# A change to a kernel

A Trainium2 kernel in raw Bass. Each change is traced through the code before it is run; then its result is given, and at the end why.

## The inputs

From the reference program:

~~~python
D_MODEL = 1024
BATCH = 1
SEQ = 1024
DEPTH = 1
D_PLE = 256
GLA_HEADS = 4
GLA_DK = 64
GLA_DV = 128
GLA_KEY = GLA_HEADS * GLA_DK
GLA_VAL = GLA_HEADS * GLA_DV
GLA_GATE_RANK = 16
GLA_GATE_NORM = 16.0
GLA_CHUNK = 64
POOL_WINDOWS = (2, 4, 8, 16)
POOL_GROUPS = len(POOL_WINDOWS)
POOL_WIDTH = D_MODEL - GLA_VAL
POOL_GC = POOL_WIDTH // POOL_GROUPS
D_MIX = GLA_VAL + POOL_WIDTH
D_IN = 2 * GLA_KEY + 2 * GLA_VAL + GLA_GATE_RANK + POOL_WIDTH
D_FF = ((8 * D_MODEL + 3 * 256 - 1) // (3 * 256)) * 256
EPS = 1e-6
kernel_name = "hybrid_gla_multiscale_pool_block"
_drawn_inputs = setup_inputs
def setup_inputs(seed: int = 0) -> dict:
    key = jax.random.key(seed)
    ks = jax.random.split(key, 20)
    f32 = jnp.float32
    def nrm(k, shape, fan_in):
        return jax.random.normal(k, shape, f32) * (fan_in ** -0.5)
    def gain(k, shape):
        return 1.0 + 0.02 * jax.random.normal(k, shape, f32)
    return {
        "x": jax.random.normal(ks[0], (BATCH, SEQ, D_MODEL), f32),
        "p": jax.random.normal(ks[1], (DEPTH, BATCH, SEQ, D_PLE), f32),
        "ln_mix": gain(ks[2], (DEPTH, D_MODEL)),
        "w_in": nrm(ks[3], (DEPTH, D_MODEL, D_IN), D_MODEL),
        "w_gate_lr": nrm(ks[4], (DEPTH, GLA_GATE_RANK, GLA_KEY), GLA_GATE_RANK),
        "b_gate": 0.1 * jax.random.normal(ks[5], (DEPTH, GLA_KEY), f32),
        "gla_norm": gain(ks[6], (DEPTH, GLA_DV)),
        "w_pool": nrm(ks[7], (DEPTH, POOL_GROUPS, POOL_GC, POOL_GC), POOL_GC),
        "pool_scale": gain(ks[8], (DEPTH, POOL_WIDTH)),
        "w_out": nrm(ks[9], (DEPTH, D_MIX, D_MODEL), D_MIX),
        "ln_ffn": gain(ks[10], (DEPTH, D_MODEL)),
        "w_ffn_gate": nrm(ks[11], (DEPTH, D_MODEL, D_FF), D_MODEL),
        "w_ffn_up": nrm(ks[12], (DEPTH, D_MODEL, D_FF), D_MODEL),
        "w_ffn_down": nrm(ks[13], (DEPTH, D_FF, D_MODEL), D_FF),
        "ln_ple": gain(ks[14], (DEPTH, D_MODEL)),
        "w_ple_gate": nrm(ks[15], (DEPTH, D_MODEL, D_MODEL), D_MODEL),
        "w_ple_proj": nrm(ks[16], (DEPTH, D_PLE, D_MODEL), D_PLE),
        "ln_final": gain(ks[17], (D_MODEL,)),
    }
def setup_inputs(seed=0):
    import zlib
    import numpy as np
    out = dict(_drawn_inputs(seed))
    spreads = {}
    factors = {'ln_mix': 3.132,
     'b_gate': 3.434,
     'gla_norm': 66.372,
     'pool_scale': 59.291,
     'ln_ffn': 13.971,
     'ln_ple': 200.0,
     'ln_final': 23.755,
     'w_ple_gate': 24.136,
     'p': 8.0,
     'w_ple_proj': 8.0}
    for name, (base, spread) in spreads.items():
        noise = np.random.default_rng([zlib.crc32(name.encode()), seed]).standard_normal(out[name].shape)
        drawn = base * np.exp(spread * noise) if base else spread * noise
        out[name] = __import__('jax').numpy.asarray(drawn.astype(out[name].dtype))
    for name, factor in factors.items():
        out[name] = (out[name] * factor).astype(out[name].dtype)
    return out
~~~

## The kernel

This version passes the check below. Parts that the changes do not touch are left out, as marked.

~~~python
from contextlib import ExitStack
import concourse.bass as bass
from concourse import mybir
F32 = mybir.dt.float32
F32R = mybir.dt.float32r
U32 = mybir.dt.uint32
ALU = mybir.AluOpType
ACT = mybir.ActivationFunctionType
P = 128
T = 1024
D = 1024
KT = D // P
TC = 512
NC = T // TC
C = 128
NCH = T // C
HEADS, DK, DV = 4, 64, 128
KEY, VAL = HEADS * DK, HEADS * DV
KP = KEY // P
RANK = 16
PLE = 256
FF = 2816
BW = 256
BT = BW // P
WINDOWS = (2, 4, 8, 16)
NG = len(WINDOWS)
HK = KT // 2
EW = HK * P
RING = 6
EPS = 1e-6
LEVELS = (64, 32, 16, 8, 4, 2, 1)
NEAR = len(LEVELS) - 1
GROUPS = FF // BW
KB = 1024
# ... lines 35 to 56 left out
NORM_FILLS = 2 * NC
# ... lines 58 to 62 left out
def const_rows():
    import numpy as np
    ident = np.eye(P, dtype=np.float32)
# ... lines 66 to 75 left out
def hybrid_block(nc, x_t, p_t, gains_in, w_in, w_gate_lr, b_gate, w_pool, w_out, w_ffn_gate, w_ffn_up,
                 w_ffn_down, w_ple_gate, w_ple_proj, consts, out):
    ctx = ExitStack()
    with ctx:
        A0 = 2 * KB
        B0, H0, W0, S0 = A0 + 64 * KB, A0 + 128 * KB, A0 + 160 * KB, A0 + 208 * KB
        def at(name, shape, offset, dt=F32):
            return nc.alloc_sbuf_tensor_at(name, shape, dt, offset=offset)
# ... lines 84 to 87 left out
        def operand(name, offset):
            return at(name + "_hi", [P, HK, TC], offset, F32R), at(name + "_lo", [P, HK, TC], offset + 8 * KB, F32R)
        t2_hi, t2_lo = operand("t2", A0)
        t3_hi, t3_lo = operand("t3", A0 + 16 * KB)
        t4_hi, t4_lo = operand("t4", A0 + 32 * KB)
        f12 = at("f12", [P, HK, TC], A0 + 16 * KB)
# ... lines 94 to 99 stand in the diff
        g_raw = [at(f"g_raw{s}", [P, KT * BW], A0 + o * KB) for s, o in enumerate((0, 40))]
        g_hi = [at(f"g_hi{s}", [P, KT * BW], A0 + o * KB, F32R) for s, o in enumerate((8, 24))]
        g_lo = [at(f"g_lo{s}", [P, KT * BW], A0 + o * KB, F32R) for s, o in enumerate((16, 32))]
        z = at("z", [P, 16, T], B0)
        pre = at("pre", [P, NCH, KEY], B0 + 48 * KB)
# ... lines 105 to 112 left out
        t1_hi, t1_lo = operand("t1", B0)
        t1_raw = at("t1_raw", [P, HK, TC], B0 + 8 * KB)
        b11_hi, b11_lo = operand("b11", B0 + 16 * KB)
        b21_hi, b21_lo = operand("b21", B0 + 32 * KB)
        b22_hi, b22_lo = operand("b22", B0 + 48 * KB)
# ... lines 118 to 132 left out
        raw_a = at("raw_a", [P, HK, BW], W0 + 24 * KB)
        raw_b = at("raw_b", [P, HK, BW], W0 + 28 * KB)
        raw_d = at("raw_d", [P, BT, D // 2], W0 + 12 * KB)
        s1_sum = at("s1_sum", [P, HK, P], W0 + 32 * KB)
        c_s1 = at("c_s1", [P, TC], W0 + 16 * KB)
        c_s2 = at("c_s2", [P, TC], W0 + 18 * KB)
        c_s5 = at("c_s5", [P, TC], W0 + 46 * KB)
        up_c = at("up_c", [P, T], W0 + 20 * KB)
# ... lines 141 to 154 left out
        rms_all = sm("rms_all", [P, T])
        ident = sm("ident", [P, P])
        ones = sm("ones", [P, P])
# ... lines 158 to 160 left out
        stat = sm("stat", [P, 4, KT])
# ... lines 162 to 169 left out
        last = sm("last", [P, KP, NCH])
# ... lines 171 to 173 left out
        sums = sm("sums", [P, T])
        gate_c = at("gate_c", [P, BT, T], squares_at)
# ... lines 176 to 179 left out
        class Ring:
            def __init__(self, name, first):
                self.filled, self.drained, self.first = sem(name + "_filled"), sem(name + "_drained"), first
            def bank(self, n):
                return pb[self.first + n % 4]
            def claim(self, n):
                if not isinstance(n, int) or n >= 4:
                    nc.tensor.wait_ge(self.drained, n - 3)
        def u_in(b):
            return 6 + 4 * (b - 2)
# ... lines 190 to 200 stand in the diff
        a_landed, b_landed, d_landed = sem("a_landed"), sem("b_landed"), sem("d_landed")
        ent_hi, ent_lo, sum_done = sem("ent_hi"), sem("ent_lo"), sem("sum_done")
        prod_done, copy_done, c_done = sem("prod_done"), sem("copy_done"), sem("c_done")
        t1_diff, f12_ready, t_sum, t_hi, t_lo = sem("t1_diff"), sem("f12_ready"), sem("t_sum"), sem("t_hi"), sem("t_lo")
        gate_scaled, up_scaled = sem("gate_scaled"), sem("up_scaled")
# ... lines 206 to 216 left out
        root_ready, recip_ready, diag_ready = sem("root_ready"), sem("recip_ready"), sem("diag_ready")
# ... lines 218 to 227 left out
        f_hi_done, f_lo_done, f_sq, f_sum = sem("f_hi_done"), sem("f_lo_done"), sem("f_sq"), sem("f_sum")
        gate_silu, gu_ready, gu_hi_ready, gu_lo_ready = (
            sem("gate_silu"), sem("gu_ready"), sem("gu_hi_ready"), sem("gu_lo_ready"))
# ... lines 231 to 239 left out
        OUT_AT = {out_tile(n): n for n in range(16)}
        def pair_order(n, half):
            return 4 * (n // 2) + 2 * half + n % 2
        def ple_tile(n):
            return (n // NC, n % NC) if n < 12 else (6 + n % 2, (n - 12) // 2)
        def both(c):
# ... lines 246 to 257 stand in the diff
        N_C = 4 * 2 * GROUPS
        a11, a21 = raw_a[:, :, 0:P], raw_a[:, :, P:2 * P]
# ... lines 260 to 265 stand in the diff
            return raw_d[:, :, (j % 2) * BW:(j % 2 + 1) * BW]
        def down_weights(e):
            return r_hi[e % RING][:].rearrange("p (k n) -> p k n", k=BT), r_lo[e % RING][:].rearrange("p (k n) -> p k n", k=BT)
        def f_place(m, c):
            hi, lo = {(0, 0): (b11_hi, b11_lo), (0, 1): (t1_hi, t1_lo), (1, 0): (b21_hi, b21_lo),
# ... lines 271 to 273 left out
        def _(sp):
            def load(s, n, dst, src):
                if not (isinstance(n, int) and n == 0):
                    sp.wait_ge(w_lo_ready[s], n)
                sp.dma_start(dst, src).then_inc(w_landed[s], 16)
# ... lines 279 to 306 left out
            def residual(k):
                sp.dma_start(h[:, k, :], x_t[k]).then_inc(x_back[k], 16)
            sp.wait_ge(aux.filled, FILL["o", 7] + 1)
            for k in range(KT // 2):
                residual(k)
            sp.wait_ge(o_scaled, 8)
            sp.wait_ge(aux.filled, F_MIX_END)
# ... lines 314 to 317 left out
            def matrix_half(w, i, half, dst, landed, free):
                sp.wait_ge(*free)
                sp.dma_start(dst[:], w[i][:, half * HK * BW:(half + 1) * HK * BW].rearrange("p (k n) -> p k n", k=HK)
                             ).then_inc(landed, 16)
            def down_half(i, half, free):
                sp.wait_ge(*free)
                sp.dma_start(raw_d[:], w_ffn_down[i].rearrange("p (k n) -> p k n", k=BT)[:, :, half * (D // 2):(half + 1) * (D // 2)]
# ... lines 325 to 339 stand in the diff
                sp.dma_start(g_raw[b % 2][:], w_ple_gate[b]).then_inc(g_landed[b % 2], 16)
            def proj_load(b):
                sp.dma_start(pp_raw[:], w_ple_proj[b]).then_inc(pp_landed, 16)
            sp.wait_ge(prod_done, N_PROD)
            gate_load(0)
            gate_load(1)
            sp.wait_ge(ent_lo, END + 4)
            sp.dma_start(p_raw[:], p_t.rearrange("k p t -> p k t")).then_inc(p_landed, 16)
            proj_load(0)
            for b in range(1, 4):
                if b < 3:
                    sp.wait_ge(g_lo_ready[(b + 1) % 2], 1)
                    gate_load(b + 1)
                sp.wait_ge(pp_lo_ready, b)
                proj_load(b)
            for c, normed in enumerate((y_first, y_second)):
                for k in range(KT):
                    sp.wait_ge(normed, k + 1)
                    sp.dma_start(out[k][:, both(c)], h[:, k, both(c)]).then_inc(out_stored, 16)
            sp.wait_ge(out_stored, 16 * NC * KT)
        @block.gpsimd
        def _(pool):
# ... lines 362 to 375 left out
            def windowed(g):
# ... lines 377 to 380 left out
                for d in range(g + 1):
                    sh, dst = 1 << d, window[:, d % 2, :]
# ... lines 383 to 410 left out
            for c in range(NC):
                pool.wait_ge(y_hi, c + 1)
                nc.gpsimd.tensor_tensor(mix_lo[:, HEADS:KT, both(c)], z[:, Z_U:Z_U + NG, both(c)],
                                        mix_hi[:, HEADS:KT, both(c)].bitcast(F32), ALU.subtract).then_inc(y_lo, 1)
            for b in range(NB + 1, NB + 4):
                block_lo(b)
            def entry_lo(first, q, src):
                pool.wait_ge(ent_hi, first + (q + 1))
                kts = src.shape[1]
# ... lines 420 to 442 stand in the diff
                    entry_lo(d * 18, D_FIRST + 7 + j, down_piece(j))
                matrix_lo(d * 18, D_FIRST + 9, d * 8 + 12, d * 32 + 48)
                for j in range(2):
                    entry_lo(d * 18, D_FIRST + 16 + j, down_piece(j))
# ... lines 447 to 452 left out
            def proj_lo(b):
                pool.wait_ge(pp_hi_ready, b + 1)
                nc.gpsimd.tensor_tensor(pp_lo[:], pp_raw[:], pp_hi[:].bitcast(F32), ALU.subtract).then_inc(pp_lo_ready, 1)
            gate_lo(0)
            proj_lo(0)
            pool.wait_ge(gu_ready, 2 * GROUPS)
# ... lines 459 to 462 left out
            for n in range(16):
# ... lines 464 to 467 left out
                else:
                    pool.wait_ge(e_sum, n)
                    nc.gpsimd.tensor_tensor(total, total, sq, ALU.add).then_inc(e_sum, 1)
# ... lines 471 to 473 left out
            pool.wait_ge(aux.drained, F_NORM4 + 2)
# ... lines 475 to 479 left out
        def _(act):
            def hi_weights(s, n, size, used=None):
# ... lines 482 to 484 left out
                nc.scalar.copy(w_hi[s][:, 0:size], w_raw[s][:, 0:size]).then_inc(w_hi_ready[s], 1)
            def block_hi(b):
                s, n = slot_of(b)
                used = None
                if b >= 2:
# ... lines 490 to 496 stand in the diff
                nc.scalar.activation(hi[:, m, both(c)], h[:, m, both(c)], ACT.Copy,
                                     scale=gains[:, gain, m:m + 1]).then_inc(hi_sem, 1)
            def square(n, m, c, sq_sem, sum_sem):
                if n >= 2:
# ... lines 501 to 510 left out
            nc.scalar.copy(w_hi[1][:, 0:half], w_raw[1][:, 0:half]).then_inc(first_hi, 1)
            nc.scalar.copy(w_hi[1][:, half:], w_raw[1][:, half:]).then_inc(w_hi_ready[1], 1)
# ... lines 513 to 570 left out
            def mix_hi_o(c):
                for hd in range(HEADS):
                    act.wait_ge(aux.drained, FILL["ot", 4 * c + hd] + 1)
                    nc.scalar.copy(mix_hi[:, hd, both(c)], gated[:, hd, both(c)]).then_inc(o_hi, 1)
# ... lines 575 to 588 left out
            block_hi(NB + 1)
            mix_hi_o(1)
            def entry_hi(q, src, *waits):
                for w in waits:
# ... lines 593 to 602 stand in the diff
                act.wait_ge(prod_done, prods7 + (idx + 1))
                if idx == 0:
                    act.wait_ge(c_done, c4)
                if idx == 5:
                    act.wait_ge(c_done, c4 + 1)
                dst, bank = {0: (c_s1, BANK_X), 1: (c_s5, BANK_W), 4: (c_s2, BANK_X), 5: (c_s1, BANK_V)}[idx]
                nc.scalar.copy(dst[:], bank[:]).then_inc(copy_done, 1)
            def gate_act(g2, k):
                act.wait_ge(gate_scaled, g2 + (k + 1))
                nc.scalar.activation(gate_c[:, k, :], gate_c[:, k, :], ACT.Silu).then_inc(gate_silu, 1)
# ... lines 613 to 618 stand in the diff
                act.wait_ge(proj.drained, U_OUT + n + 1)
                m, c = out_tile(n)
                hi, lo = f_place(m, c)
                if (m // HK, c) == (0, 1):
                    act.wait_ge(t1_diff, m + 1)
                    src = t1_raw[:, m, :]
                else:
# ... lines 626 to 665 stand in the diff
                        return [(prod_done, d * 14 + 14), (aux.filled, d * 16 + F_DOWN)]
                    if q < 7:
                        return [(prod_done, d * 14 + (14 + q + 1))]
                    if q < 9:
# ... lines 670 to 741 left out
                    nc.scalar.activation(h[:, m, both(c)], h[:, m, both(c)], ACT.Copy, scale=gains[:, 3, m:m + 1]
                                         ).then_inc(h_gained, 1)
            root(3, 1)
        @block.vector
# ... lines 746 to 752 stand in the diff
            def norm_diag(norm, c):
                dve.wait_ge(root_ready, 2 * norm + c + 1)
                r = stat[:, 3, 4 * c:4 * c + 4]
                V.reciprocal(r, stat[:, 1, 4 * c:4 * c + 4]).then_inc(recip_ready, 1)
                dve.wait_ge(recip_ready, 2 * norm + c + 1)
                V.tensor_tensor(sums[:, both(c)].rearrange("p (t c) -> p t c", c=P),
# ... lines 759 to 765 stand in the diff
                for c in range(NC):
                    norm_var(f0, c)
                    norm_diag(norm, c)
                    norm_take(f0, c)
                dve.wait_ge(aux.drained, f0 + NORM_FILLS)
            def lo_tile(n, m, c, gain, hi, lo, hi_sem, lo_sem):
# ... lines 772 to 775 left out
            def add_squares(n, m, c, sq_sem, sum_sem):
                dve.wait_ge(sq_sem, n + 1)
                if m == 0:
                    V.tensor_copy(sums[:, both(c)], squares[:, n % 2, :]).then_inc(sum_sem, 1)
# ... lines 780 to 866 left out
            def drain(kind, n):
# ... lines 868 to 926 left out
                else:
                    s, r, c = LEVELS[kind], n % 2, n // 2
                    dst = attn[:, r, 4 * c:4 * c + 4, :, :].rearrange("p t a (n s) -> p (t a) n s", s=2 * s)
                    dst = dst[:, :, :, s:2 * s]
# ... lines 931 to 1017 left out
            def f_feed(n):
                m, c = out_tile(n)
                hi, lo = f_place(m, c)
                dve.wait_ge(f_hi_done, n + 1)
                V.scalar_tensor_tensor(out=lo, in0=t1_raw[:, m, :] if (m // HK, c) == (0, 1) else h[:, m, both(c)],
                                       scalar=gains[:, 1, m:m + 1], in1=hi.bitcast(F32), op0=ALU.mult, op1=ALU.subtract
                                       ).then_inc(f_lo_done, 1)
                add_squares(n, m, c, f_sq, f_sum)
            for n in range(16):
                m, c = out_tile(n)
                dve.wait_ge(x_back[m], 16)
                dve.wait_ge(proj.filled, U_OUT + n + 1)
                V.tensor_tensor(h[:, m, both(c)], h[:, m, both(c)], proj.bank(U_OUT + n)[:], ALU.add
                                ).then_inc(proj.drained, 1)
                if (m // HK, c) == (0, 1):
                    dve.wait_ge(proj.drained, U_OUT + n + 1)
                    V.tensor_tensor(t1_raw[:, m, :], h[:, m, both(1)], h[:, m, both(0)], ALU.subtract
                                    ).then_inc(t1_diff, 1)
                if n:
                    f_feed(n - 1)
            f_feed(15)
# ... lines 1039 to 1053 stand in the diff
                                ).then_inc(t_lo, 1)
            def c_tile(dst, idx, prods7, c4, k):
                bank, copied, need = {0: (BANK_Y, c_s1, 1), 1: (BANK_W, c_s2, 3), 2: (BANK_X, c_s5, 3), 3: (BANK_X, c_s1, 4)}[k]
# ... lines 1057 to 1062 stand in the diff
                    c_tile(gate_c[:, 0, both(1)], 5, prods7, c4, 1)
                else:
# ... lines 1065 to 1071 stand in the diff
                    c_tile(up_c[:, both(1)], 5, prods7, c4, 1)
                else:
                    dve.wait_ge(gu_ready, g2 + 1)
# ... lines 1075 to 1084 stand in the diff
            def ffn_add(d, n, m, c):
# ... lines 1086 to 1107 stand in the diff
                for row in range(2):
# ... lines 1109 to 1122 stand in the diff
                    e_low(n - 1)
            e_low(15)
            norm_var(F_NORM3, 0)
            norm_diag(2, 0)
            norm_take(F_NORM3, 0)
            norm_var(F_NORM3, 1)
            dve.wait_ge(aux.drained, F_NORM3 + 3)
            for pair in range(8):
                ns = (2 * pair, 2 * pair + 1)
                for n in ns:
                    if n == 1:
                        norm_diag(2, 1)
                        norm_take(F_NORM3, 1)
                        dve.wait_ge(aux.drained, F_NORM3 + 4)
                    u = U_PLE + pair_order(n, 0)
                    dve.wait_ge(proj.filled, u + 1)
# ... lines 1139 to 1163 left out
        def _(pe):
            M = nc.tensor.matmul
# ... lines 1166 to 1169 left out
            def unit(n, w_h, w_l, tiles, m, x_h, x_l, c, kts=KT, ready=None):
                wh = w_h[:, 0:kts * tiles * P].rearrange("p (k n) -> p k n", k=kts)
                wl = w_l[:, 0:kts * tiles * P].rearrange("p (k n) -> p k n", k=kts)
# ... lines 1173 to 1178 left out
                i.then_inc(proj.filled, 1)
            def v_unit(n, s, j):
                wh, wl = (w[s][:].rearrange("p (k n) -> p k n", k=KT) for w in (w_hi, w_lo))
                for t in (2 * j, 2 * j + 1):
                    bank, rows = proj.bank(n)[:, (t % 2) * BW:(t % 2 + 1) * BW], slice(t * C, (t + 1) * C)
                    for k in range(KT):
# ... lines 1185 to 1191 stand in the diff
                    i = M(aux.bank(f)[:, t:t + 1], sums[:, (4 * c + t) * P:(4 * c + t + 1) * P], ones[:, 0:1],
                          start=True, stop=True)
# ... lines 1194 to 1200 stand in the diff
                f = FILL[kind, n]
                r, c = n % 2, n // 2
                rows = slice(r * DK, (r + 1) * DK)
                if kind == "o" and n == 0:
# ... lines 1205 to 1307 left out
            for b in range(2, NB):
                s, n = slot_of(b)
                pe.wait_ge(w_lo_ready[s], n + 1)
# ... lines 1311 to 1321 left out
            for b in range(4):
                s, n = slot_of(NB + b)
                pe.wait_ge(w_lo_ready[s], n + 1)
                for j in range(4):
                    u = U_OUT + 4 * b + j
                    proj.claim(u)
                    m, c = out_tile(4 * b + j)
# ... lines 1329 to 1335 stand in the diff
                wh, wl = weights(q)
                for k in range(HK):
                    if ready is not None:
# ... lines 1339 to 1366 stand in the diff
                cols = slice((m % 2) * P, (m % 2 + 1) * P)
                for k in range(BT):
                    i = split3(aux.bank(F_DOWN + n)[:], wh[:, k, cols], wl[:, k, cols], g_h[:, k, both(c)], g_l[:, k, both(c)],
                               k == 0, k == BT - 1)
                i.then_inc(aux.filled, 1)
            def down_half(d, half):
                for j in (2 * half, 2 * half + 1):
                    q = D_FIRST + 7 + 7 * half + j
# ... lines 1375 to 1382 stand in the diff
                down_half(d, 0)
                matrix(d * 18, D_FIRST + 9, d * 8 + 12)
                down_half(d, 1)
            pe.wait_ge(gu_lo_ready, 2 * GROUPS)
            for n in range(16):
                m, c = n % KT, n // KT
                if c == 0 and m % 2 == 0:
                    pe.wait_ge(ent_lo, END + m // 2 + 1)
                down_unit(GROUPS - 1, END + m // 2, n, m, c, end_hi, end_lo)
            pe.wait_ge(c_done, N_C)
            for pair in range(8):
# ... lines 1394 to 1396 left out
                for n in ns:
# ... lines 1398 to 1400 left out
                    unit(u, g_hi[s], g_lo[s], BT, m % 2, e_hi, e_lo, c,
                         ready=(lambda k: pe.wait_ge(e_lo_done, KT * n + k + 1)) if n < 2 else None)
# ... lines 1403 to 1467 left out
~~~

## The check

Each version is built for the chip and then run in the instruction-level simulator with its race detector on. The run must end, and the outputs must be finite and agree with the reference within bounds. A version can fail by a data race, a semaphore race, a deadlock, NaN or inf, wrong values, a read of memory that it has not written, or a refusal by the build. The simulator fills memory that was never written with NaN and refuses most reads of bytes that still belong to an earlier tile. The race detector takes semaphore waits and drains, with what follows from them, as order. Queue order serves between TensorE's matmuls and transposes, except in the row-tile case below; on another engine it does not order a compute instruction's write after an earlier compute instruction's read, whatever the distance. It also counts as data races, when nothing orders them, two engines on one PSUM bank and 32-partition quadrant, reads included; two matmuls from different row tiles of one tiling mode into one bank and quadrant; and two Pool instructions in which different Q7 cores both read or both write the same 16 partitions, the cores being counted from each operand's start partition. A wait on an engine's compute instruction covers its earlier compute instructions. Most reads of SBUF or PSUM bytes last written under another tensor's name are refused, padding included.

## Change 1, to the kernel above

~~~diff
--- before.py
+++ after.py
@@ -94,6 +94,9 @@
         t2_raw, t3_raw, t4_raw = (at(f"t{j}_raw", [P, HK, TC], A0 + o * KB) for j, o in ((2, 8), (3, 24), (4, 40)))
         gu_hi = at("gu_hi", [P, BT, T], A0 + 48 * KB, F32R)
         gu_lo = at("gu_lo", [P, BT, T], A0 + 56 * KB, F32R)
+        raw_a0 = at("raw_a0", [P, HK, BW], A0 + 48 * KB)
+        raw_b0 = at("raw_b0", [P, HK, BW], A0 + 52 * KB)
+        c_s50 = at("c_s50", [P, TC], A0 + 56 * KB)
         end_hi = at("end_hi", [P, BT, T], A0 + 24 * KB, F32R)
         end_lo = at("end_lo", [P, BT, T], A0 + 32 * KB, F32R)
         ple_t = at("ple_t", [P, 2, TC], A0 + 48 * KB)
@@ -190,11 +193,12 @@
         U_OUT = u_in(NB)
         U_PLE = U_OUT + 16
         F_NORM1, F_NORM2 = 0, F_MIX_END
-        F_DOWN = F_NORM2 + NORM_FILLS
+        F_DOWN = F_NORM2 + 3
         F_NORM3 = F_DOWN + 16 * GROUPS
         F_NORM4 = F_NORM3 + NORM_FILLS
         proj, aux = Ring("proj", 0), Ring("aux", 4)
         BANK_X, BANK_W, BANK_Y, BANK_V = (proj.bank(U_OUT + 12 + j) for j in range(4))
+        OPEN_X, OPEN_W, OPEN_V = (BANK_X, BANK_V), (BANK_W, aux.bank(F_NORM2 + 3)), BANK_Y
         w_landed = [sem(f"w_landed{s}") for s in range(2)]
         w_hi_ready = [sem(f"w_hi_ready{s}") for s in range(2)]
         w_lo_ready = [sem(f"w_lo_ready{s}") for s in range(2)]
@@ -246,12 +250,11 @@
             return slice(c * TC, (c + 1) * TC)
         def slot_of(b):
             return b % 2, b // 2
-        def sums_fill(f0, c):
-            return f0 + c if f0 == F_NORM2 else f0 + 2 * c
-        def spread_fill(f0, c):
-            return f0 + 2 + c if f0 == F_NORM2 else f0 + 2 * c + 1
         def first_entry(mat):
-            return 7 * mat if mat < 2 else D_FIRST + 18 * (mat // 2 - 1) + 9 * (mat % 2)
+            return D_FIRST + 18 * (mat // 2 - 1) + 9 * (mat % 2)
+        OPENING = [(0, 0), (0, 1), (0, 2), (0, 3), (1, 0), (1, 1), (1, 2), (1, 3),
+                   (0, 4), (0, 5), (0, 6), (1, 4), (1, 5), (1, 6)]
+        OPEN_AT = {key: e for e, key in enumerate(OPENING)}
         D_FIRST = 14
         END = D_FIRST + 18 * (GROUPS - 1)
         N_PROD = 7 * 2 * GROUPS
@@ -260,6 +263,9 @@
         a12, a22 = raw_b[:, :, 0:P], raw_b[:, :, P:2 * P]
         s1_at = s1_sum[:]
         SOURCE = [a11, s1_at, a12, a12, a11, a22, a21]
+        o11, o21 = raw_a0[:, :, 0:P], raw_a0[:, :, P:2 * P]
+        o12, o22 = raw_b0[:, :, 0:P], raw_b0[:, :, P:2 * P]
+        OPEN_SOURCE = [SOURCE, [o11, s1_at, o12, o12, o11, o22, o21]]
         def weights(e):
             return r_hi[e % RING][:].rearrange("p (k n) -> p k n", k=HK), r_lo[e % RING][:].rearrange("p (k n) -> p k n", k=HK)
         def down_piece(j):
@@ -325,15 +331,15 @@
                              ).then_inc(d_landed, 16)
             matrix_half(w_ffn_gate, 0, 0, raw_a, a_landed, (w_lo_ready[1], 6))
             matrix_half(w_ffn_gate, 0, 1, raw_b, b_landed, (w_lo_ready[1], 6))
-            for i in range(GROUPS):
-                if i:
-                    matrix_half(w_ffn_gate, i, 0, raw_a, a_landed, (ent_lo, first_entry(2 * i - 1) + 7))
-                    matrix_half(w_ffn_gate, i, 1, raw_b, b_landed, (ent_lo, first_entry(2 * i - 1) + 6))
-                    down_half(i - 1, 0, (ent_lo, first_entry(2 * i)) if i > 1 else (proj.filled, U_OUT + 16))
+            matrix_half(w_ffn_up, 0, 0, raw_a0, a_landed, (proj.filled, U_OUT + 16))
+            matrix_half(w_ffn_up, 0, 1, raw_b0, b_landed, (proj.filled, U_OUT + 16))
+            for i in range(1, GROUPS):
+                matrix_half(w_ffn_gate, i, 0, raw_a, a_landed, (ent_lo, first_entry(2 * i - 1) + 7 if i > 1 else OPEN_AT[0, 6] + 1))
+                matrix_half(w_ffn_gate, i, 1, raw_b, b_landed, (ent_lo, first_entry(2 * i - 1) + 6 if i > 1 else OPEN_AT[0, 5] + 1))
+                down_half(i - 1, 0, (ent_lo, first_entry(2 * i)) if i > 1 else (proj.filled, U_OUT + 16))
                 matrix_half(w_ffn_up, i, 0, raw_a, a_landed, (ent_lo, first_entry(2 * i) + 7))
                 matrix_half(w_ffn_up, i, 1, raw_b, b_landed, (ent_lo, first_entry(2 * i) + 6))
-                if i:
-                    down_half(i - 1, 1, (ent_lo, first_entry(2 * i) + 9))
+                down_half(i - 1, 1, (ent_lo, first_entry(2 * i) + 9))
             down_half(GROUPS - 1, 0, (ent_lo, END))
             down_half(GROUPS - 1, 1, (ent_lo, END + 2))
             def gate_load(b):
@@ -420,23 +426,27 @@
                 nc.gpsimd.tensor_tensor(r_lo[q % RING][:].rearrange("p (k n) -> p k n", k=kts), src,
                                         r_hi[q % RING][:].bitcast(F32).rearrange("p (k n) -> p k n", k=kts), ALU.subtract
                                         ).then_inc(ent_lo, 1)
-            def matrix_lo(first, q, sums4, halves16):
+            def matrix_lo(first, q, sums4, halves16, source=SOURCE, end=7):
                 def lo(idx):
-                    entry_lo(first, q + idx, SOURCE[idx])
+                    entry_lo(first, q + idx, source[idx])
+                p11, _, p12, _, _, p22, p21 = source
                 lo(0)
                 pool.wait_ge(b_landed, halves16 + 16)
-                nc.gpsimd.tensor_tensor(s1_at, a21, a22, ALU.add).then_inc(sum_done, 1)
+                nc.gpsimd.tensor_tensor(s1_at, p21, p22, ALU.add).then_inc(sum_done, 1)
                 lo(1)
                 lo(2)
-                nc.gpsimd.tensor_tensor(a21, a11, a21, ALU.subtract).then_inc(sum_done, 1)
+                nc.gpsimd.tensor_tensor(p21, p11, p21, ALU.subtract).then_inc(sum_done, 1)
                 pool.wait_ge(sum_done, sums4 + 2)
-                nc.gpsimd.tensor_tensor(a11, s1_at, a11, ALU.subtract).then_inc(sum_done, 1)
+                nc.gpsimd.tensor_tensor(p11, s1_at, p11, ALU.subtract).then_inc(sum_done, 1)
                 pool.wait_ge(sum_done, sums4 + 3)
-                nc.gpsimd.tensor_tensor(a12, a12, a11, ALU.subtract).then_inc(sum_done, 1)
-                for idx in range(3, 7):
+                nc.gpsimd.tensor_tensor(p12, p12, p11, ALU.subtract).then_inc(sum_done, 1)
+                for idx in range(3, end):
                     lo(idx)
-            matrix_lo(0, 0, 0, 0)
-            matrix_lo(0, 7, 4, 16)
+            for mat in range(2):
+                matrix_lo(0, OPEN_AT[mat, 0], 4 * mat, 16 * mat, OPEN_SOURCE[mat], end=4)
+            for e in range(8, D_FIRST):
+                mat, idx = OPENING[e]
+                entry_lo(0, e, OPEN_SOURCE[mat][idx])
             with pool.Fori(0, GROUPS - 1) as d:
                 matrix_lo(d * 18, D_FIRST, d * 8 + 8, d * 32 + 32)
                 for j in range(2):
@@ -490,7 +500,7 @@
                     used = (proj.filled, {2: 4, 3: 6}.get(b, u_in(b - 1) if b < NB + 2 else U_OUT + 4 * (b - NB - 1)))
                 hi_weights(s, n, KT * (P * BLOCKS_IN[b][1] if b < NB else BW), used)
             def root(norm, c):
-                act.wait_ge(aux.drained, sums_fill((F_NORM1, F_NORM2, F_NORM3, F_NORM4)[norm], c) + 1)
+                act.wait_ge(aux.drained, (F_NORM1, F_NORM2, F_NORM3, F_NORM4)[norm] + 2 * c + 1)
                 nc.scalar.activation(stat[:, 1, 4 * c:4 * c + 4], stat[:, 0, 4 * c:4 * c + 4], ACT.Sqrt
                                      ).then_inc(root_ready, 1)
             def hi_tile(m, c, gain, hi, hi_sem):
@@ -593,10 +603,10 @@
                     act.wait_ge(*w)
                 kts = src.shape[1]
                 nc.scalar.copy(r_hi[q % RING][:].rearrange("p (k n) -> p k n", k=kts), src).then_inc(ent_hi, 1)
-            def matrix_hi(q, idx, sums4, halves16, *waits):
+            def matrix_hi(q, idx, sums4, halves16, *waits, source=SOURCE):
                 ready = [(a_landed, halves16 + 16), (sum_done, sums4 + 1), (b_landed, halves16 + 16), (sum_done, sums4 + 4),
                          (sum_done, sums4 + 3), (b_landed, halves16 + 16), (sum_done, sums4 + 2)][idx]
-                entry_hi(q, SOURCE[idx], ready, *waits)
+                entry_hi(q, source[idx], ready, *waits)
             def product_copy(idx, prods7, c4):
                 if idx not in (0, 1, 4, 5):
                     return
@@ -613,6 +623,17 @@
             def gu_high(g2, k, hi):
                 act.wait_ge(gu_ready, g2 + (k + 1))
                 nc.scalar.copy(hi[:, k, :], gate_c[:, k, :]).then_inc(gu_hi_ready, 1)
+            def opening_hi(e, *waits):
+                mat, idx = OPENING[e]
+                matrix_hi(e, idx, 4 * mat, 16 * mat, *waits, source=OPEN_SOURCE[mat])
+            def opening_copy(p, dst, bank, *waits):
+                act.wait_ge(prod_done, p + 1)
+                for w in waits:
+                    act.wait_ge(*w)
+                nc.scalar.copy(dst[:], bank[:]).then_inc(copy_done, 1)
+            def sum_high(hi, raw, k, nth):
+                act.wait_ge(t_sum, 3 * k + nth)
+                nc.scalar.copy(hi[:, k, :], raw[:, k, :]).then_inc(t_hi, 1)
             for n in range(16):
                 if n in (4, 8):
                     block_hi(NB + 1 + n // 4)
@@ -626,40 +647,49 @@
                     src = h[:, m, both(c)]
                 nc.scalar.activation(hi, src, ACT.Copy, scale=gains[:, 1, m:m + 1]).then_inc(f_hi_done, 1)
                 square(n, m, c, f_sq, f_sum)
-                if n == 12:
-                    matrix_hi(0, 0, 0, 0, (proj.filled, U_OUT + 12))
-                if n in (13, 14):
-                    matrix_hi(n - 12, n - 12, 0, 0)
+                if n in (12, 13, 14):
+                    opening_hi(n - 12, (proj.filled, U_OUT + 12))
             act.wait_ge(proj.filled, U_OUT + 16)
             for k in range(HK):
                 nc.scalar.activation(f12[:, k, :], h[:, k, both(1)], ACT.Copy, scale=gains[:, 1, k:k + 1]
                                      ).then_inc(f12_ready, 1)
-            matrix_hi(3, 3, 0, 0, (w_lo_ready[0], 7))
-            matrix_hi(4, 4, 0, 0)
+            opening_hi(3, (w_lo_ready[0], 7))
+            opening_copy(0, c_s1, OPEN_X[0])
+            opening_hi(4)
+            opening_copy(1, c_s5, OPEN_W[0])
+            sum_high(t2_hi, t2_raw, 0, 2)
+            opening_hi(5)
+            opening_hi(6, (prod_done, 1))
+            sum_high(t2_hi, t2_raw, 1, 2)
+            sum_high(t2_hi, t2_raw, 2, 2)
+            opening_copy(4, c_s1, OPEN_X[1], (c_done, 1))
+            sum_high(t2_hi, t2_raw, 3, 2)
+            opening_copy(5, c_s50, OPEN_W[1])
+            opening_hi(7, (prod_done, 2))
+            opening_hi(8, (prod_done, 3))
             for k in range(HK):
-                act.wait_ge(t_sum, 3 * k + 2)
-                nc.scalar.copy(t2_hi[:, k, :], t2_raw[:, k, :]).then_inc(t_hi, 1)
-            matrix_hi(5, 5, 0, 0)
-            product_copy(0, 0, 0)
-            matrix_hi(6, 6, 0, 0, (prod_done, 1))
+                sum_high(t4_hi, t4_raw, k, 3)
+            opening_hi(9, (prod_done, 4))
+            act.wait_ge(aux.drained, F_NORM2 + 1)
+            nc.scalar.activation(stat[:, 1, :], stat[:, 0, :], ACT.Sqrt).then_inc(root_ready, 2)
             for k in range(HK):
-                act.wait_ge(t_sum, 3 * k + 3)
-                nc.scalar.copy(t4_hi[:, k, :], t4_raw[:, k, :]).then_inc(t_hi, 1)
-            product_copy(1, 0, 0)
-            matrix_hi(7, 0, 4, 16, (prod_done, 2))
-            for k in range(HK):
-                nc.scalar.copy(t3_hi[:, k, :], t3_raw[:, k, :]).then_inc(t_hi, 1)
-            root(1, 0)
-            root(1, 1)
-            for k in range(3, 14):
-                e = k + 5
+                sum_high(t3_hi, t3_raw, k, 1)
+            for p in range(5, 14):
+                e = p + 5
                 if e < D_FIRST:
-                    matrix_hi(e, e - 7, 4, 16, (prod_done, e - 5))
+                    opening_hi(e, (prod_done, e - 5))
                 else:
                     matrix_hi(e, e - D_FIRST, 8, 32, (prod_done, e - 5))
-                product_copy(k % 7, 7 * (k // 7), 4 * (k // 7))
-                if k in (8, 9):
-                    gate_act(0, k - 8)
+                if p == 8:
+                    opening_copy(p, c_s2, OPEN_X[0])
+                if p == 9:
+                    opening_copy(p, c_s1, OPEN_V, (c_done, 2))
+                if p == 11:
+                    opening_copy(p, c_s2, OPEN_X[1], (c_done, 3))
+                if p == 12:
+                    opening_copy(p, c_s1, OPEN_V, (c_done, 5))
+            for tile in range(BT):
+                gate_act(0, tile)
             def ffn_steps(d, last=False):
                 def released(q):
                     if q < 0:
@@ -746,7 +776,7 @@
         def _(dve):
             V = nc.vector
             def norm_var(f0, c):
-                f = sums_fill(f0, c)
+                f = f0 + 2 * c
                 dve.wait_ge(aux.filled, f + 1)
                 V.tensor_scalar(stat[:, 0, 4 * c:4 * c + 4], aux.bank(f)[:, 0:4], 1.0 / D, EPS, ALU.mult, ALU.add
                                 ).then_inc(aux.drained, 1)
@@ -759,7 +789,7 @@
                                 ident[:].unsqueeze(1).broadcast_to([P, 4, P]),
                                 r.unsqueeze(2).broadcast_to([P, 4, P]), ALU.mult).then_inc(diag_ready, 1)
             def norm_take(f0, c):
-                f = spread_fill(f0, c)
+                f = f0 + 2 * c + 1
                 dve.wait_ge(aux.filled, f + 1)
                 V.tensor_copy(rms_all[:, both(c)], aux.bank(f)[:]).then_inc(aux.drained, 1)
             def norm_stats(f0, norm):
@@ -1039,15 +1069,13 @@
             def sum_tile(out, h_at, k, in1, op):
                 V.scalar_tensor_tensor(out=out, in0=h_at, scalar=gains[:, 1, k:k + 1], in1=in1, op0=ALU.mult, op1=op
                                        ).then_inc(t_sum, 1)
-            for k in range(HK):
+            def sum_tiles(k):
                 dve.wait_ge(f12_ready, k + 1)
                 sum_tile(t3_raw[:, k, :], h[:, HK + k, both(1)], HK + k, f12[:, k, :], ALU.subtract)
                 dve.wait_ge(t_sum, 3 * k + 1)
                 sum_tile(t2_raw[:, k, :], h[:, k, both(0)], k, t3_raw[:, k, :], ALU.add)
                 dve.wait_ge(t_sum, 3 * k + 2)
                 sum_tile(t4_raw[:, k, :], h[:, HK + k, both(0)], HK + k, t2_raw[:, k, :], ALU.subtract)
-            norm_var(F_NORM2, 0)
-            norm_var(F_NORM2, 1)
             def sum_low(n, raw, hi, lo, k):
                 dve.wait_ge(t_hi, n + 1)
                 V.tensor_tensor(lo[:, k, :], raw[:, k, :], hi[:, k, :].bitcast(F32), ALU.subtract
@@ -1057,6 +1085,18 @@
                 dve.wait_ge(prod_done, prods7 + idx)
                 dve.wait_ge(copy_done, c4 + need)
                 V.tensor_tensor(dst, copied[:], bank[:], ALU.add).then_inc(c_done, 1)
+            def opening_tile(dst, mat, idx, copies, copied, bank):
+                dve.wait_ge(prod_done, OPEN_AT[mat, idx] + 1)
+                dve.wait_ge(copy_done, copies)
+                V.tensor_tensor(dst, copied[:], bank[:], ALU.add).then_inc(c_done, 1)
+            def gate_scale(g2, row):
+                V.tensor_tensor(gate_c[:, row, :], gate_c[:, row, :], rms_all[:], ALU.mult).then_inc(gate_scaled, 1)
+            def up_scale(g2, row):
+                V.tensor_tensor(up_c[:], up_c[:], rms_all[:], ALU.mult).then_inc(up_scaled, 1)
+            def up_gate(g2, row):
+                dve.wait_ge(up_scaled, g2 + (row + 1))
+                dve.wait_ge(gate_silu, g2 + (row + 1))
+                V.tensor_tensor(gate_c[:, row, :], gate_c[:, row, :], up_c[:], ALU.mult).then_inc(gu_ready, 1)
             def gate_row(g2, prods7, c4, row):
                 if row == 0:
                     c_tile(gate_c[:, 0, both(0)], 3, prods7, c4, 0)
@@ -1065,7 +1105,7 @@
                     c_tile(gate_c[:, 1, both(1)], 7, prods7, c4, 2)
                     c_tile(gate_c[:, 1, both(0)], 7, prods7, c4, 3)
                 dve.wait_ge(c_done, c4 + (2 * row + 2))
-                V.tensor_tensor(gate_c[:, row, :], gate_c[:, row, :], rms_all[:], ALU.mult).then_inc(gate_scaled, 1)
+                gate_scale(g2, row)
             def up_row(g2, prods7, c4, row):
                 if row == 0:
                     c_tile(up_c[:, both(0)], 3, prods7, c4, 0)
@@ -1075,10 +1115,7 @@
                     c_tile(up_c[:, both(1)], 7, prods7, c4, 2)
                     c_tile(up_c[:, both(0)], 7, prods7, c4, 3)
                 dve.wait_ge(c_done, c4 + (2 * row + 2))
-                V.tensor_tensor(up_c[:], up_c[:], rms_all[:], ALU.mult).then_inc(up_scaled, 1)
-                dve.wait_ge(up_scaled, g2 + (row + 1))
-                dve.wait_ge(gate_silu, g2 + (row + 1))
-                V.tensor_tensor(gate_c[:, row, :], gate_c[:, row, :], up_c[:], ALU.mult).then_inc(gu_ready, 1)
+                up_scale(g2, row)
             def gu_low(g2, k, hi, lo):
                 dve.wait_ge(gu_hi_ready, g2 + (k + 1))
                 V.tensor_tensor(lo[:, k, :], gate_c[:, k, :], hi[:, k, :].bitcast(F32), ALU.subtract).then_inc(gu_lo_ready, 1)
@@ -1086,22 +1123,45 @@
                 dve.wait_ge(aux.filled, d * 16 + (F_DOWN + n + 1))
                 V.tensor_tensor(h[:, m, both(c)], h[:, m, both(c)], aux.bank(F_DOWN + n)[:], ALU.add
                                 ).then_inc(aux.drained, 1)
+            for k in range(3):
+                sum_tiles(k)
+            opening_tile(gate_c[:, 0, both(0)], 0, 2, 1, c_s1, BANK_Y)
+            sum_tiles(3)
             for k in range(HK):
                 sum_low(k, t2_raw, t2_hi, t2_lo, k)
+            dve.wait_ge(aux.filled, F_NORM2 + 1)
+            V.tensor_scalar(stat[:, 0, :], aux.bank(F_NORM2)[:, 0:KT], 1.0 / D, EPS, ALU.mult, ALU.add).then_inc(aux.drained, 1)
+            opening_tile(up_c[:, both(0)], 1, 2, 3, c_s1, BANK_Y)
             for k in range(HK):
                 sum_low(HK + k, t4_raw, t4_hi, t4_lo, k)
-            norm_diag(1, 0)
-            norm_diag(1, 1)
             for k in range(HK):
                 sum_low(2 * HK + k, t3_raw, t3_hi, t3_lo, k)
-            norm_take(F_NORM2, 0)
-            norm_take(F_NORM2, 1)
-            dve.wait_ge(aux.drained, F_NORM2 + NORM_FILLS)
+            dve.wait_ge(root_ready, 4)
+            V.reciprocal(stat[:, 3, :], stat[:, 1, :]).then_inc(recip_ready, 2)
+            dve.wait_ge(recip_ready, 4)
+            V.tensor_tensor(sums[:].rearrange("p (t c) -> p t c", c=P), ident[:].unsqueeze(1).broadcast_to([P, KT, P]),
+                            stat[:, 3, :].unsqueeze(2).broadcast_to([P, KT, P]), ALU.mult).then_inc(diag_ready, 2)
+            opening_tile(gate_c[:, 0, both(1)], 0, 4, 5, c_s2, OPEN_W[0])
+            for c in range(NC):
+                dve.wait_ge(aux.filled, F_NORM2 + 2 + c)
+                V.tensor_copy(rms_all[:, both(c)], aux.bank(F_NORM2 + 1 + c)[:]).then_inc(aux.drained, 1)
+            opening_tile(gate_c[:, 1, both(1)], 0, 6, 5, c_s5, OPEN_X[0])
+            opening_tile(gate_c[:, 1, both(0)], 0, 6, 6, c_s1, OPEN_X[0])
+            dve.wait_ge(aux.drained, F_DOWN)
+            dve.wait_ge(c_done, 5)
             for row in range(2):
-                gate_row(0, 0, 0, row)
-            for row in range(2):
-                up_row(0, 7, 4, row)
-            with dve.Fori(0, GROUPS - 1) as d:
+                gate_scale(0, row)
+            opening_tile(up_c[:, both(1)], 1, 4, 7, c_s2, OPEN_W[1])
+            dve.wait_ge(c_done, 6)
+            up_scale(0, 0)
+            up_gate(0, 0)
+            dve.wait_ge(gu_ready, 1)
+            opening_tile(up_c[:, both(1)], 1, 6, 7, c_s50, OPEN_X[1])
+            opening_tile(up_c[:, both(0)], 1, 6, 8, c_s1, OPEN_X[1])
+            dve.wait_ge(c_done, 8)
+            up_scale(0, 1)
+            up_gate(0, 1)
+            def ffn_group(d, last=False):
                 for k in range(BT):
                     gu_low(d * 2, k, gu_hi, gu_lo)
                 dve.wait_ge(gu_lo_ready, d * 2 + 2)
@@ -1109,14 +1169,20 @@
                     gate_row(d * 2 + 2, d * 14 + 14, d * 8 + 8, row)
                 for n in range(8):
                     ffn_add(d, n, n // 4 * 2 + n % 4 // 2, n % 2)
-                for row in range(2):
-                    up_row(d * 2 + 2, d * 14 + 21, d * 8 + 12, row)
+                up_row(d * 2 + 2, d * 14 + 21, d * 8 + 12, 0)
+                up_gate(d * 2 + 2, 0)
+                up_row(d * 2 + 2, d * 14 + 21, d * 8 + 12, 1)
                 for n in range(8, 16):
                     ffn_add(d, n, n // 4 * 2 + n % 4 // 2, n % 2)
+                    if n == 9:
+                        up_gate(d * 2 + 2, 1)
+                    if last and n in (11, 13):
+                        gu_low(2 * GROUPS - 2, (n - 11) // 2, end_hi, end_lo)
+            with dve.Fori(0, GROUPS - 2) as d:
+                ffn_group(d)
+            ffn_group(GROUPS - 2, last=True)
             def e_low(n):
                 lo_tile(n, n % KT, n // KT, 2, e_hi, e_lo, e_hi_done, e_lo_done)
-            for k in range(BT):
-                gu_low(2 * GROUPS - 2, k, end_hi, end_lo)
             for n in range(16):
                 ffn_add(GROUPS - 1, n, n % KT, n // KT)
                 if n:
@@ -1185,7 +1251,7 @@
                         i = split3(bank, a_hi[:, k, rows], a_lo[:, k, rows], wh[:, k, :], wl[:, k, :], k == 0, k == KT - 1)
                 i.then_inc(proj.filled, 1)
             def token_sums(f0, c, ready):
-                f = sums_fill(f0, c)
+                f = f0 + 2 * c
                 pe.wait_ge(*ready)
                 aux.claim(f)
                 for t in range(4):
@@ -1194,7 +1260,7 @@
                 i.then_inc(aux.filled, 1)
             def spread_rms(f0, norm, c):
                 pe.wait_ge(diag_ready, 2 * norm + c + 1)
-                f = spread_fill(f0, c)
+                f = f0 + 2 * c + 1
                 aux.claim(f)
                 M(aux.bank(f)[:], ones[:], sums[:, both(c)], start=True, stop=True).then_inc(aux.filled, 1)
             def fill(kind, n):
@@ -1329,7 +1395,7 @@
                     unit(u, w_hi[s], w_lo[s], BT, m % 2, mix_hi, mix_lo, c, ready=mix_ready(c) if b == 0 and m == 0 else None)
                     if b == 0:
                         fills_after(NB, j)
-            def product(idx, q, lo_wait, waits, bank, x_h, x_l, start, stop, ready=None):
+            def product(idx, q, lo_wait, waits, bank, x_h, x_l, start, ready=None):
                 pe.wait_ge(ent_lo, lo_wait)
                 for w in waits:
                     pe.wait_ge(*w)
@@ -1339,28 +1405,40 @@
                         pe.wait_ge(*ready(k))
                     M(bank[:], wh[:, k, :], x_h[:, k, :], start=start and k == 0, stop=False, skip_group_check=True)
                     M(bank[:], wh[:, k, :], x_l[:, k, :], start=False, stop=False, skip_group_check=True)
-                    i = M(bank[:], wl[:, k, :], x_h[:, k, :], start=False, stop=stop and k == HK - 1, skip_group_check=True)
+                    i = M(bank[:], wl[:, k, :], x_h[:, k, :], start=False, stop=k == HK - 1, skip_group_check=True)
                 i.then_inc(prod_done, 1)
-            def matrix(d18, q, c4, first=False):
-                opening = [[(proj.drained, U_OUT + 13)], [(proj.drained, U_OUT + 14)], [(proj.drained, U_OUT + 15)], [], [],
-                           [(proj.drained, U_OUT + 16)], []]
+            operands = [(b11_hi, b11_lo), (t1_hi, t1_lo), (b21_hi, b21_lo), (b22_hi, b22_lo), (t2_hi, t2_lo), (t4_hi, t4_lo),
+                        (t3_hi, t3_lo)]
+            def matrix(d18, q, c4):
                 hazards = [[(c_done, c4)], [], [], [(copy_done, c4 + 2)], [(copy_done, c4 + 1)], [], [(copy_done, c4 + 3)]]
-                fed = [lambda k: (f_lo_done, OUT_AT[k, 0] + 1), lambda k: (f_lo_done, OUT_AT[k, 1] + 1),
-                       lambda k: (f_lo_done, OUT_AT[HK + k, 0] + 1), lambda k: (f_lo_done, OUT_AT[HK + k, 1] + 1),
-                       lambda k: (t_lo, k + 1), lambda k: (t_lo, HK + k + 1), lambda k: (t_lo, 2 * HK + k + 1)]
-                plan = [(BANK_X, b11_hi, b11_lo, True, True), (BANK_W, t1_hi, t1_lo, True, True),
-                        (BANK_Y, b21_hi, b21_lo, True, True), (BANK_W, b22_hi, b22_lo, False, True),
-                        (BANK_X, t2_hi, t2_lo, False, True), (BANK_V, t4_hi, t4_lo, True, True),
-                        (BANK_X, t3_hi, t3_lo, False, True)]
-                for idx, (bank, x_h, x_l, start, stop) in enumerate(plan):
-                    product(idx, q + idx, d18 + (q + idx + 1), (opening[idx] if first else []) + hazards[idx], bank, x_h, x_l,
-                            start, stop, fed[idx] if first else None)
-                    if first and idx == 3:
-                        token_sums(F_NORM2, 0, (f_sum, 15))
-                        token_sums(F_NORM2, 1, (f_sum, 16))
-                    if first and idx == 6:
-                        spread_rms(F_NORM2, 1, 0)
-                        spread_rms(F_NORM2, 1, 1)
+                banks = [BANK_X, BANK_W, BANK_Y, BANK_W, BANK_X, BANK_V, BANK_X]
+                for idx in range(7):
+                    product(idx, q + idx, d18 + (q + idx + 1), hazards[idx], banks[idx], *operands[idx], idx in (0, 1, 2, 5))
+            def opening_matrices():
+                hazards = {(0, 0): [(proj.drained, U_OUT + 13)], (0, 1): [(proj.drained, U_OUT + 14)],
+                           (0, 2): [(proj.drained, U_OUT + 15)], (0, 3): [(copy_done, 2)],
+                           (1, 0): [(proj.drained, U_OUT + 16)], (1, 1): [(aux.drained, F_NORM2)], (1, 2): [(c_done, 1)],
+                           (1, 3): [(copy_done, 4)], (0, 4): [(copy_done, 1)], (0, 5): [(c_done, 2)], (0, 6): [(copy_done, 5)],
+                           (1, 4): [(copy_done, 3)], (1, 5): [(copy_done, 6)], (1, 6): [(copy_done, 7)]}
+                fed = {(0, 0): lambda k: (f_lo_done, OUT_AT[k, 0] + 1), (0, 1): lambda k: (f_lo_done, OUT_AT[k, 1] + 1),
+                       (0, 2): lambda k: (f_lo_done, OUT_AT[HK + k, 0] + 1), (0, 3): lambda k: (f_lo_done, OUT_AT[HK + k, 1] + 1),
+                       (0, 4): lambda k: (t_lo, k + 1), (0, 5): lambda k: (t_lo, HK + k + 1),
+                       (0, 6): lambda k: (t_lo, 2 * HK + k + 1)}
+                for e, (mat, idx) in enumerate(OPENING):
+                    bank = [OPEN_X[mat], OPEN_W[mat], BANK_Y, OPEN_W[mat], OPEN_X[mat], OPEN_V, OPEN_X[mat]][idx]
+                    product(idx, e, e + 1, hazards[mat, idx], bank, *operands[idx], idx in (0, 1, 2, 5), fed.get((mat, idx)))
+                    if (mat, idx) == (1, 0):
+                        pe.wait_ge(f_sum, 16)
+                        aux.claim(F_NORM2)
+                        for t in range(KT):
+                            i = M(aux.bank(F_NORM2)[:, t:t + 1], sums[:, t * P:(t + 1) * P], ones[:, 0:1], start=True, stop=True)
+                        i.then_inc(aux.filled, 1)
+                    if (mat, idx) == (0, 6):
+                        pe.wait_ge(diag_ready, 4)
+                        for c in range(NC):
+                            aux.claim(F_NORM2 + 1 + c)
+                            M(aux.bank(F_NORM2 + 1 + c)[:], ones[:], sums[:, both(c)], start=True, stop=True
+                              ).then_inc(aux.filled, 1)
             def down_unit(d, q, n, m, c, g_h, g_l):
                 pe.wait_ge(aux.drained, d * 16 + (F_DOWN + n - 3))
                 wh, wl = down_weights(q)
@@ -1375,8 +1453,7 @@
                     pe.wait_ge(ent_lo, d * 18 + (q + 1))
                     for n in range(4 * j, 4 * j + 4):
                         down_unit(d, q, n, 2 * j + n % 4 // 2, n % 2, gu_hi, gu_lo)
-            matrix(0, 0, 0, first=True)
-            matrix(0, 7, 4)
+            opening_matrices()
             with pe.Fori(0, GROUPS - 1) as d:
                 matrix(d * 18, D_FIRST, d * 8 + 8)
                 pe.wait_ge(gu_lo_ready, d * 2 + 2)
~~~

### Trace

1. Hunks in order.
 - Aliases `raw_a0`, `raw_b0`, `c_s50` at A0+48, +52, +56 KiB, over `gu_hi`/`gu_lo`.
 - `F_DOWN` becomes `F_NORM2 + 3`; `OPEN_X/W/V` are named; the fill helpers go; `OPENING` interleaves matrices 0 and 1; `OPEN_SOURCE` is added.
 - SP loads `w_ffn_up` half 0 into `raw_a0` (`a_landed`) and half 1 into `raw_b0` (`b_landed`), both behind `proj.filled`.
 - Pool `matrix_lo` takes `source` and `end`; entries 8–13 follow.
 - ACT: `root` index, opening entries, copies and `t_hi` order.
 - DVE: norm fill maths, `opening_tile`, split `up_row`/`up_gate`, a peeled last group.
 - PE: `opening_matrices`, three aux fills instead of four.

2. Aliased space. `raw_a0` is 4*256*4 = 4096 bytes, A0+48..52 KiB; `raw_b0` is 52..56; `c_s50` is 56..58. `gu_hi[:,0]` shares 48..52 and `gu_lo[:,0]` shares 56..60. Could ACT write `gu_hi[:,0]` while Pool still reads `raw_a0` for entry 13 (o21)? ACT issues entry 15 first, which waits `sum_done` 9. That increment comes from Pool after its entry 13, and Pool's entry 13 waits `ent_hi` 14. Both reads are covered. `c_s50` is read by the DVE tile that raises `c_done` to 7; DVE then waits `c_done` 8 before `gu_low`. No overlap remains there.

3. PSUM banks, with products numbered by position. Copies: p0 to 1, p1 to 2, p4 to 3, p5 to 4, p8 to 5, p9 to 6, p11 to 7, p12 to 8. `c_done`: (0,2) 1, (1,2) 2, (0,4) 3, (0,6) 4 and 5, (1,4) 6, (1,6) 7 and 8. PE refills X0 at position 8 after `copy_done` 1 and at 10 after 5; W0 at 3 after 2; Y at 6 after `c_done` 1, at 9 after `c_done` 2, at 12 after `copy_done` 6; V as X1 at 11 after 3 and at 13 after 7; the aux bank at 7 after 4. Position 5 takes that aux bank behind `(aux.drained, F_NORM2)`. The first loop product waits `c_done` 8. Each refill has its reader's count.

4. Scratch reuse: `c_s1` is rewritten by p4 after `c_done` 1, by p9 after 2, by p12 after 5; `c_s2` by p11 after 3. Each matches the tile that read the old copy.

5. Can the opening deadlock? DVE's first tile needs position 2 and p0's copy, both ahead of any need for `sum_tiles(3)`. ACT's p4 copy needs `c_done` 1, supplied by that tile. PE position 9 needs `c_done` 2; DVE's (1,2) needs copy 3 and position 6, plus the variance fill issued after position 4. `root_ready` follows before the diagonal. The loop's first `raw_a` load needs `ent_lo` 11 and ACT asks for entry 14 only at p = 9, after issuing entry 13. No cycle shows.

6. Now the landing semaphores. The first pair is:
 `matrix_half(w_ffn_gate, 0, 0, raw_a, a_landed, (w_lo_ready[1], 6))` and its `raw_b` counterpart. Then `matrix_half(w_ffn_up, 0, 0, raw_a0, a_landed, (proj.filled, U_OUT + 16))`.
 Consumers: `opening_hi(0)` waits `(a_landed, 16)`; `opening_hi(2)` and Pool's `matrix_lo` wait `(b_landed, 16)`. The question is whether the second load on a semaphore can be issued before the first has landed and been seen.

7. Removed order: formerly the second load waited `(ent_lo, first_entry(2 * i) + 7)`, that is 7 at i = 0, and 6 for `raw_b`. Those entries come after the consumers' landing waits. That wait is gone for matrix 1, since the destinations no longer collide.

8. Does `proj.filled >= U_OUT + 16` imply the same? PE's last out unit is u = U_OUT+15. `claim` waits `drained` >= U_OUT+12, which is DVE's adds n = 0..11. Before add 11 DVE has done `f_feed(9)`, needing `f_hi_done` 10, which ACT raises at n = 9. ACT reaches `opening_hi(0)` only at n = 12, after that tile's copy. PE also needs the last out-weight block: ACT's `block_hi(NB+3)` stands at n = 8, and Pool's `block_lo(NB+3)` stands before `matrix_lo(0, ...)`. `residual` uses its own `x_back[k]`. So nothing on this chain waits on `a_landed` or `b_landed`. The operand memory is not involved either: PE's out units read `w_hi`/`w_lo`, not `raw_a`.

9. Could SP's own order save it? SP waits before issuing the second DMA, but `dma_start` returns at issue. The Trainium skill's DMA page says completion is not FIFO per issuing engine. It also warns that two DMAs in flight on one semaphore let a wait for the first pass on the second's increments, and advises one semaphore per in-flight slot. In this code the second pair may be issued while ACT still stands at n = 10 and has waited on neither semaphore. Then `a_landed >= 16` can be met by parts of either load, and entry 0 would be copied from a `raw_a` not fully landed. Similarly for `b_landed >= 16` on Pool.

10. Does timing close it? The first pair starts at `w_lo_ready[1]` 6, several out units earlier, so it usually lands first in practice. That gives likely right values, yet it is no order that a semaphore wait supplies. The wait for 16 and the second increment are unordered.

11. Remaining places. The later loads on these semaphores wait `ent_lo` 11 and 10. Those entries come after `ent_lo` 5, whose ACT entry 4 waited `(a_landed, 32)`, and Pool's matrix 1 waited `b_landed` 32; these are ordered. `F_DOWN` at +3: down unit 0 reuses the aux bank of `OPEN_W[1]` only after `gu_lo_ready` 2, past DVE's read. In the peeled group, `gu_low` on `end_hi` at n = 11 depends on ACT's order, whose lines are left out.

12. The opening's banks, scratch and space all close. The one open place is the pair of shared landing counts: a second DMA increment on `a_landed`/`b_landed` gated by `proj.filled` alone. It is independent of data values and present in the graph of waits on every schedule. A detector following waits should report waits that different increments can meet, before any data consequence. The forecast is a semaphore race.

Verdict before the run: it fails with a semaphore race (chance of passing: 22 in 100).

### Result

The version failed with a semaphore race.

~~~text
SemaphoreRace: SP (I-220) increments semaphore 110:a_landed from 16 to 32 and is not ordered after Activation (I-995)'s wait for it >= 16, which can be met by SP (I-216) (incremented it to 16) and also by this update: on hardware the wait may pass after either.
~~~

## Trying a fix

Steps 8 and 9 found this: I-216 is the `raw_a` load, I-220 the `raw_a0` load, and I-995 the Activation wait for `a_landed` 16. The repair must order each second load after the first landing; `b_landed` has the same slip, so SP waits on both.

~~~diff
--- before.py
+++ after.py
@@ -332,4 +332,6 @@
             matrix_half(w_ffn_gate, 0, 0, raw_a, a_landed, (w_lo_ready[1], 6))
             matrix_half(w_ffn_gate, 0, 1, raw_b, b_landed, (w_lo_ready[1], 6))
+            sp.wait_ge(a_landed, 16)
+            sp.wait_ge(b_landed, 16)
             matrix_half(w_ffn_up, 0, 0, raw_a0, a_landed, (proj.filled, U_OUT + 16))
             matrix_half(w_ffn_up, 0, 1, raw_b0, b_landed, (proj.filled, U_OUT + 16))
~~~

An increment ordered after those a `>=` wait counted is safe, even if not after the wait itself. SP now holds both second loads until the first pair has landed, and that pair needs nothing later, so no cycle arises. Counts and space stay unchanged. The third loads follow `ent_lo` 11 and 10, behind Activation's waits for 32. The remaining risk is a fault elsewhere in the new opening or the peeled last group, where several lines are left out. Chance of passing: 80 in 100.

The patched version passed the check.

The pass confirms the `a_landed` race gone, and `b_landed` clean with both waits in; no run tested either alone, and the patched version was not run on a chip. It cures the fault and keeps the early loads, giving up the overlap of the two pairs' transfers; `raw_a0` also waits for `b_landed`. "The repair must order each second load after the first landing" is too strict: a semaphore of its own for each second load also serves. "Behind Activation's waits for 32" is not true of every such wait: Activation's entry 12 waits `b_landed` 32 too, and `ent_lo` 10 does not put the third `raw_b` load after it. That load is safe because `ent_lo` 10 comes after entry 6's wait for `b_landed` 32, so its increment is ordered after the two that entry 12's wait counts.

## Why change 1 failed

The deciding rule, as the wait detector applies it: an increment that a `>=` wait did not count is safe when it is ordered after that wait, or after the increments that it counted. The old up loads had the first kind of order, from `ent_lo` 7 and 6, counts reached only after matrix 0's landing waits. On a chip, entry 0 could be copied from a partly landed `raw_a`; not run.

The trace in hindsight. Step 8 decided it, with steps 7 and 9 for the lost wait and the shared counts; recounted, its chain from `claim` to `f_hi_done` 10 holds. Step 6 leaves out ACT's entry 9, which also waits `b_landed` 16, after its wait for 32. Step 11 leaves out entry 12's wait for `b_landed` 32; its conclusion that the later loads are ordered holds by the second kind of order. Step 8 rests partly on left-out PE lines of the out units, and step 10's "several out units earlier" on the left-out value of `NB`; its "likely right values" were not run. The result settles the `a_landed` pair; the `b_landed` pair was not reported. The patched version adds only two SP waits and passed the check, so the bank, scratch and deadlock closings stand there.

To carry over. When a load moves to its own buffer and its old wait is dropped, check whether that wait also kept a shared landing semaphore's next increment behind every wait on it for a lower count, or behind the increments that those waits count; a free destination does not make a shared count safe.
